# Moving the sample tokens' expert dot products from the expert-product phase into the output phase of the PEER layer, with GELU, weighting and weighted sums rescheduled

A Trainium2 kernel in raw Bass, reviewed for correctness before it was run.

## The reference

~~~python
import math
import jax, jax.numpy as jnp
from jax import lax
import numpy as np
D_MODEL = 1024
BATCH = 1
SEQ = 256
DEPTH = 2
DEC_BATCH = 8
DEC_SEQ = 4
PAST_LEN = 2048
PAGE_SIZE = 128
N_MIXERS = 2
N_A_LAYERS = (DEPTH + 1) // 2
N_B_LAYERS = DEPTH // 2
S5_GROUP = 16
S5_GROUPS = D_MODEL // S5_GROUP
S5_STATE = 64
S5_DT_MIN = 1e-3
S5_DT_MAX = 1e-1
HG_EXPAND = 128
HG_HEADS = D_MODEL // HG_EXPAND
HG_DK = HG_EXPAND
HG_FDIM = HG_HEADS * HG_DK
HG_DV = D_MODEL // HG_HEADS
HG_CHUNK = 64
PEER_HEADS = 8
PEER_NKEYS = 128
PEER_EXPERTS = PEER_NKEYS * PEER_NKEYS
PEER_TOPK = 16
PEER_DKEY = 256
PEER_HALF = PEER_DKEY // 2
PEER_BLOCK = 256
RMS_EPS = 1e-6
kernel_name = "hybrid_s5_hgrn2_peer_step"
F32 = jnp.float32
def _rmsnorm(x, w):
    xf = x.astype(F32)
    y = xf * lax.rsqrt(jnp.mean(xf * xf, axis=-1, keepdims=True) + RMS_EPS)
    return (y * w.astype(F32)).astype(x.dtype)
def _complex_affine_combine(e1, e2):
    a1r, a1i, b1r, b1i = e1
    a2r, a2i, b2r, b2i = e2
    return (a1r * a2r - a1i * a2i,
            a1r * a2i + a1i * a2r,
            a2r * b1r - a2i * b1i + b2r,
            a2r * b1i + a2i * b1r + b2i)
def _s5_mixer(h, s0_re, s0_im, lam_re, lam_im, log_dt, b_re, b_im, c_re, c_im, d, w_glu):
    nb, L, _ = h.shape
    u = h.astype(F32).reshape(nb, L, S5_GROUPS, S5_GROUP)
    lr = jnp.minimum(lam_re.astype(F32), -1e-4)
    li = lam_im.astype(F32)
    dt = jnp.exp(log_dt.astype(F32))[:, None]
    mag = jnp.exp(lr * dt)
    ang = li * dt
    ab_re = mag * jnp.cos(ang)
    ab_im = mag * jnp.sin(ang)
    den = lr * lr + li * li
    nr = ab_re - 1.0
    zr = (nr * lr + ab_im * li) / den
    zi = (ab_im * lr - nr * li) / den
    br = b_re.astype(F32)
    bi = b_im.astype(F32)
    bb_re = zr[..., None] * br - zi[..., None] * bi
    bb_im = zr[..., None] * bi + zi[..., None] * br
    bu_re = jnp.einsum('blgh,gph->lbgp', u, bb_re)
    bu_im = jnp.einsum('blgh,gph->lbgp', u, bb_im)
    a_re = jnp.broadcast_to(ab_re[None, None], (L, 1, S5_GROUPS, S5_STATE))
    a_im = jnp.broadcast_to(ab_im[None, None], (L, 1, S5_GROUPS, S5_STATE))
    acr, aci, sr, si = lax.associative_scan(_complex_affine_combine, (a_re, a_im, bu_re, bu_im), axis=0)
    s0r = s0_re.astype(F32)[None]
    s0i = s0_im.astype(F32)[None]
    st_re = sr + acr * s0r - aci * s0i
    st_im = si + acr * s0i + aci * s0r
    y = (jnp.einsum('lbgp,ghp->blgh', st_re, c_re.astype(F32))
         - jnp.einsum('lbgp,ghp->blgh', st_im, c_im.astype(F32))
         + d.astype(F32).reshape(S5_GROUPS, S5_GROUP) * u)
    y = jax.nn.gelu(y.reshape(nb, L, D_MODEL), approximate=False).astype(h.dtype)
    z = y @ w_glu
    out = z[..., :D_MODEL] * jax.nn.sigmoid(z[..., D_MODEL:])
    return out, st_re[-1].astype(s0_re.dtype), st_im[-1].astype(s0_im.dtype)
def _gla_chunked(q, k, v, logf, S0):
    nb, L, H, DK = q.shape
    C = math.gcd(L, HG_CHUNK)
    NC = L // C
    def to_chunks(t):
        return t.reshape(nb, NC, C, H, t.shape[-1]).transpose(1, 0, 3, 2, 4)
    qc, kc, vc, lc = to_chunks(q), to_chunks(k), to_chunks(v), to_chunks(logf)
    b = jnp.cumsum(lc, axis=3)
    b_last = b[:, :, :, C - 1:C, :]
    b_mid = b[:, :, :, C // 2:C // 2 + 1, :]
    scores = jnp.einsum('nbhtk,nbhsk->nbhts', qc * jnp.exp(b - b_mid), kc * jnp.exp(b_mid - b))
    causal = jnp.tril(jnp.ones((C, C), dtype=bool))
    scores = jnp.where(causal, scores, 0.0)
    o_intra = jnp.einsum('nbhts,nbhsv->nbhtv', scores, vc)
    q_inter = qc * jnp.exp(b)
    kv = jnp.einsum('nbhsk,nbhsv->nbhkv', kc * jnp.exp(b_last - b), vc)
    decay = jnp.exp(b_last[:, :, :, 0, :])
    def step(S, xs):
        qi, dec, kvi = xs
        o = jnp.einsum('bhtk,bhkv->bhtv', qi, S)
        return dec[..., None] * S + kvi, o
    S_last, o_inter = lax.scan(step, S0, (q_inter, decay, kv))
    o = (o_intra + o_inter).transpose(1, 0, 3, 2, 4).reshape(nb, L, H, v.shape[-1])
    return o, S_last
def _hgrn2_mixer(h, S0, w_in, lb, norm_w, w_out):
    nb, L, _ = h.shape
    proj = h @ w_in
    q, fz, iv, g = jnp.split(proj, [HG_FDIM, 2 * HG_FDIM, 2 * HG_FDIM + D_MODEL], axis=-1)
    q = jax.nn.silu(q.astype(F32)).reshape(nb, L, HG_HEADS, HG_DK)
    fz = fz.astype(F32).reshape(nb, L, HG_HEADS, HG_DK)
    lbh = lb.astype(F32).reshape(HG_HEADS, HG_DK)
    logf = jnp.logaddexp(jnp.log(lbh), jnp.log1p(-lbh) + jax.nn.log_sigmoid(fz))
    k = (1.0 - lbh) * jax.nn.sigmoid(-fz)
    v = iv.astype(F32).reshape(nb, L, HG_HEADS, HG_DV)
    o, S_last = _gla_chunked(q, k, v, logf, S0.astype(F32))
    o = o * lax.rsqrt(jnp.mean(o * o, axis=-1, keepdims=True) + RMS_EPS)
    o = o * norm_w.astype(F32) * jax.nn.silu(g.astype(F32).reshape(nb, L, HG_HEADS, HG_DV))
    out = o.reshape(nb, L, D_MODEL).astype(h.dtype) @ w_out
    return out, S_last.astype(S0.dtype)
def _peer_ffn(h, w_q, keys1, keys2, u_tab, v_tab):
    nb, L, D = h.shape
    T = nb * L
    x = h.reshape(T, D)
    q = (x @ w_q).astype(F32).reshape(T, PEER_HEADS, PEER_DKEY)
    s1 = jnp.einsum('thd,nd->thn', q[..., :PEER_HALF], keys1.astype(F32))
    s2 = jnp.einsum('thd,nd->thn', q[..., PEER_HALF:], keys2.astype(F32))
    v1, i1 = lax.top_k(s1, PEER_TOPK)
    v2, i2 = lax.top_k(s2, PEER_TOPK)
    cand = (v1[..., :, None] + v2[..., None, :]).reshape(T, PEER_HEADS, PEER_TOPK * PEER_TOPK)
    cidx = (i1[..., :, None] * PEER_NKEYS + i2[..., None, :]).reshape(T, PEER_HEADS, PEER_TOPK * PEER_TOPK)
    sc, pos = lax.top_k(cand, PEER_TOPK)
    idx = jnp.take_along_axis(cidx, pos, axis=-1).reshape(T, PEER_HEADS * PEER_TOPK)
    gate = jax.nn.softmax(sc, axis=-1).reshape(T, PEER_HEADS * PEER_TOPK).astype(x.dtype)
    blk = min(PEER_BLOCK, T)
    nblk = -(-T // blk)
    pad = nblk * blk - T
    xb = jnp.pad(x, ((0, pad), (0, 0))).reshape(nblk, blk, D)
    ib = jnp.pad(idx, ((0, pad), (0, 0))).reshape(nblk, blk, PEER_HEADS * PEER_TOPK)
    gb = jnp.pad(gate, ((0, pad), (0, 0))).reshape(nblk, blk, PEER_HEADS * PEER_TOPK)
    def block(args):
        xi, ii, gi = args
        act = jax.nn.gelu(jnp.einsum('tkd,td->tk', u_tab[ii], xi), approximate=False) * gi
        return jnp.einsum('tk,tkd->td', act, v_tab[ii])
    out = lax.map(block, (xb, ib, gb)).reshape(nblk * blk, D)[:T]
    return out.reshape(nb, L, D)
def _trunk(x, s5_re, s5_im, s_hg, norm_mix, norm_ffn, norm_final, s5_lambda_re, s5_lambda_im,
           s5_log_dt, s5_b_re, s5_b_im, s5_c_re, s5_c_im, s5_d, s5_w_glu, hg_w_in, hg_lower_bounds,
           hg_norm_w, hg_w_out, peer_w_q, peer_keys1, peer_keys2, peer_u, peer_v):
    lb_all = jnp.cumsum(jax.nn.softmax(hg_lower_bounds.astype(F32), axis=0), axis=0)
    lb_all = lb_all - lb_all[0:1]
    new_re, new_im, new_hg = [], [], []
    for i in range(DEPTH):
        h = _rmsnorm(x, norm_mix[i])
        j = i // N_MIXERS
        if i % N_MIXERS == 0:
            y, sr, si = _s5_mixer(h, s5_re[j], s5_im[j], s5_lambda_re[j], s5_lambda_im[j], s5_log_dt[j],
                                  s5_b_re[j], s5_b_im[j], s5_c_re[j], s5_c_im[j], s5_d[j], s5_w_glu[j])
            new_re.append(sr)
            new_im.append(si)
        else:
            y, S = _hgrn2_mixer(h, s_hg[j], hg_w_in[j], lb_all[i], hg_norm_w[j], hg_w_out[j])
            new_hg.append(S)
        x = x + y
        x = x + _peer_ffn(_rmsnorm(x, norm_ffn[i]), peer_w_q[i], peer_keys1[i], peer_keys2[i],
                          peer_u[i], peer_v[i])
    return _rmsnorm(x, norm_final), jnp.stack(new_re), jnp.stack(new_im), jnp.stack(new_hg)
def setup_inputs(seed: int = 0) -> dict:
    key = jax.random.key(seed)
    ks = jax.random.split(key, 26)
    def nrm(k, shape, s):
        return jax.random.normal(k, shape, F32) * s
    n_idx = jnp.arange(S5_STATE, dtype=F32)
    g_shape = (N_A_LAYERS, S5_GROUPS, S5_STATE)
    return {
        "x_prompt": nrm(ks[0], (BATCH, SEQ, D_MODEL), 1.0),
        "x_sample": nrm(ks[1], (DEC_BATCH, DEC_SEQ, D_MODEL), 1.0),
        "state_s5_re": nrm(ks[2], (N_A_LAYERS, DEC_BATCH, S5_GROUPS, S5_STATE), 0.1),
        "state_s5_im": nrm(ks[3], (N_A_LAYERS, DEC_BATCH, S5_GROUPS, S5_STATE), 0.1),
        "state_hgrn": nrm(ks[4], (N_B_LAYERS, DEC_BATCH, HG_HEADS, HG_DK, HG_DV), 0.5),
        "norm_mix": 1.0 + nrm(ks[5], (DEPTH, D_MODEL), 0.01),
        "norm_ffn": 1.0 + nrm(ks[6], (DEPTH, D_MODEL), 0.01),
        "norm_final": 1.0 + nrm(ks[7], (D_MODEL,), 0.01),
        "s5_lambda_re": -0.5 + nrm(ks[8], g_shape, 0.01),
        "s5_lambda_im": math.pi * n_idx + nrm(ks[9], g_shape, 0.01),
        "s5_log_dt": jax.random.uniform(ks[10], (N_A_LAYERS, S5_GROUPS), F32,
                                        math.log(S5_DT_MIN), math.log(S5_DT_MAX)),
        "s5_b_re": nrm(ks[11], (N_A_LAYERS, S5_GROUPS, S5_STATE, S5_GROUP), (2 * S5_GROUP) ** -0.5),
        "s5_b_im": nrm(ks[12], (N_A_LAYERS, S5_GROUPS, S5_STATE, S5_GROUP), (2 * S5_GROUP) ** -0.5),
        "s5_c_re": nrm(ks[13], (N_A_LAYERS, S5_GROUPS, S5_GROUP, S5_STATE), S5_STATE ** -0.5),
        "s5_c_im": nrm(ks[14], (N_A_LAYERS, S5_GROUPS, S5_GROUP, S5_STATE), S5_STATE ** -0.5),
        "s5_d": nrm(ks[15], (N_A_LAYERS, D_MODEL), 1.0),
        "s5_w_glu": nrm(ks[16], (N_A_LAYERS, D_MODEL, 2 * D_MODEL), D_MODEL ** -0.5),
        "hg_w_in": nrm(ks[17], (N_B_LAYERS, D_MODEL, 2 * HG_FDIM + 2 * D_MODEL), D_MODEL ** -0.5),
        "hg_lower_bounds": nrm(ks[18], (DEPTH, HG_FDIM), 0.1),
        "hg_norm_w": 1.0 + nrm(ks[19], (N_B_LAYERS, HG_DV), 0.01),
        "hg_w_out": nrm(ks[20], (N_B_LAYERS, D_MODEL, D_MODEL), D_MODEL ** -0.5),
        "peer_w_q": nrm(ks[21], (DEPTH, D_MODEL, PEER_HEADS * PEER_DKEY), D_MODEL ** -0.5),
        "peer_keys1": nrm(ks[22], (DEPTH, PEER_NKEYS, PEER_HALF), PEER_HALF ** -0.5),
        "peer_keys2": nrm(ks[23], (DEPTH, PEER_NKEYS, PEER_HALF), PEER_HALF ** -0.5),
        "peer_u": nrm(ks[24], (DEPTH, PEER_EXPERTS, D_MODEL), D_MODEL ** -0.5),
        "peer_v": nrm(ks[25], (DEPTH, PEER_EXPERTS, D_MODEL), PEER_HEADS ** -0.5),
    }
def reference(x_prompt, x_sample, state_s5_re, state_s5_im, state_hgrn, norm_mix, norm_ffn, norm_final,
              s5_lambda_re, s5_lambda_im, s5_log_dt, s5_b_re, s5_b_im, s5_c_re, s5_c_im, s5_d, s5_w_glu,
              hg_w_in, hg_lower_bounds, hg_norm_w, hg_w_out, peer_w_q, peer_keys1, peer_keys2, peer_u, peer_v):
    nbp = x_prompt.shape[0]
    z_s5 = jnp.zeros((N_A_LAYERS, nbp, S5_GROUPS, S5_STATE), state_s5_re.dtype)
    z_hg = jnp.zeros((N_B_LAYERS, nbp, HG_HEADS, HG_DK, HG_DV), state_hgrn.dtype)
    y_prompt, s5_re_p, s5_im_p, hg_p = _trunk(
        x_prompt, z_s5, z_s5, z_hg, norm_mix, norm_ffn, norm_final, s5_lambda_re, s5_lambda_im,
        s5_log_dt, s5_b_re, s5_b_im, s5_c_re, s5_c_im, s5_d, s5_w_glu, hg_w_in, hg_lower_bounds,
        hg_norm_w, hg_w_out, peer_w_q, peer_keys1, peer_keys2, peer_u, peer_v)
    y_sample, s5_re_s, s5_im_s, hg_s = _trunk(
        x_sample, state_s5_re, state_s5_im, state_hgrn, norm_mix, norm_ffn, norm_final, s5_lambda_re,
        s5_lambda_im, s5_log_dt, s5_b_re, s5_b_im, s5_c_re, s5_c_im, s5_d, s5_w_glu, hg_w_in,
        hg_lower_bounds, hg_norm_w, hg_w_out, peer_w_q, peer_keys1, peer_keys2, peer_u, peer_v)
    return (y_prompt, y_sample, s5_re_p, s5_im_p, hg_p, s5_re_s, s5_im_s, hg_s)
_drawn_inputs = setup_inputs
def setup_inputs(seed=0):
    import zlib
    import numpy as np
    out = dict(_drawn_inputs(seed))
    spreads = {}
    factors = {}
    for name, (base, spread) in spreads.items():
        noise = np.random.default_rng([zlib.crc32(name.encode()), seed]).standard_normal(out[name].shape)
        drawn = base * np.exp(spread * noise) if base else spread * noise
        out[name] = __import__('jax').numpy.asarray(drawn.astype(out[name].dtype))
    for name, factor in factors.items():
        out[name] = (out[name] * factor).astype(out[name].dtype)
    return out
~~~

## The kernel before

This version passed the check below.

Parts that the change does not touch are left out, as marked.

~~~python
from contextlib import ExitStack
import numpy as np
import concourse.bass as bass
from concourse import mybir
F32 = mybir.dt.float32
F16 = mybir.dt.float16
I32 = mybir.dt.int32
U32 = mybir.dt.uint32
ACT = mybir.ActivationFunctionType
ALU = mybir.AluOpType
AX = mybir.AxisListType
ds = bass.ds
P = 128
D = 1024
KC = D // P
TP, NB, LS = 256, 8, 4
TS = NB * LS
T = TP + TS
TILES = [(0, P), (P, P), (2 * P, TS)]
PAIRS = 32
GH = 16
QC = 4
HH = 8
CH = 64
NCH = TP // CH
PH, NK, TK = 8, 128, 16
RECTS = [(0, 1, 16), (1, 1, 8), (2, 2, 5), (4, 4, 3), (8, 8, 1)]
NC_ = sum(r * c for _, r, c in RECTS)
GT = 8
RING = 4
BLK = KC * P
EPS = 1e-6
F_LEAST = 2.0 ** -64
LOWEST = -3.0e38
SC = 16.0
UNSC = 1.0 / (SC * SC)
UA = 28
SEGMENTS = [("glu", 16), ("wq0", 16), ("ua0", UA), ("ub0", NK - UA), ("v0", NK), ("win", 32), ("wout", 8),
# ... lines 39 to 43 left out
BY_POOL = {"wq0", "ua0", "wq1", "ua1", "win"}
# ... lines 45 to 48 left out
N_BLOCKS = dict(SEGMENTS)
QH = PH // 4
SLOTS = QH * TK
BUFS = 3
class Count:
# ... lines 54 to 67 left out
    def leave(self, trips):
        assert self.n - self.start == self.per, (self.n - self.start, self.per)
        self.n, self.loop = self.start + trips * self.per, None
def build(nc, t_in, t_out):
    with ExitStack() as ctx:
        def sb(name, shape, dt=F32):
            return ctx.enter_context(nc.sbuf_tensor(name, shape, dt))
        def sem(name):
            return ctx.enter_context(nc.semaphore(name))
        big = sb("big", [P, NK * T])
        TAIL = NK * TP
# ... lines 79 to 108 left out
        ps = ctx.enter_context(nc.psum_tensor("ps", [P, 8, 512], F32))
# ... lines 110 to 154 left out
        HALF = BLK // 2
# ... lines 156 to 187 left out
        def split_pool(g, name):
            with g.Fori(0, N_BLOCKS[name] // RING) as i:
                for k in range(RING):
                    split_lo(g, name, i, k)
        def per_block(eng, name, split, post, a=0, b=None, ahead=0, following=()):
            trips = N_BLOCKS[name] // RING
            b = trips if b is None else b
            def body(i, first, last):
                for k in range(RING):
                    if split and not (last and k >= 2):
                        split(eng, name, i, k + 2)
                    elif split and k - 2 < len(following):
                        split(eng, following[k - 2], 0, k - 2)
                    post(i, k, first)
            if split and a == 0:
                for k in range(ahead, 2):
                    split(eng, name, 0, k)
            if a == 0:
                body(0, True, trips == 1)
                a = 1
            end = b - 1 if b == trips else b
            if a + 1 == end:
                body(a, False, False)
            elif a < end:
                with eng.Fori(a, end) as i:
                    body(i, False, False)
# ... lines 214 to 220 left out
        def project(pe, name, wait_bank, after=None, a=0, b=None, inputs=None, n=T):
            def post(i, k, first):
# ... lines 223 to 231 left out
                if after:
                    after(i, k, first)
            per_block(pe, name, None, post, a, b)
        def high_part(c):
            return nc.scalar.activation(hs[:, 0, c, :], hT[:, c, :], ACT.Copy, scale=SC)
# ... lines 237 to 239 left out
        def x_chunk(eng, k, c):
            if k == 0:
                eng.wait_ge(s_x, 16)
            elif k == 1:
                eng.wait_ge(glu_x, c + 1)
            elif k == 3:
                eng.wait_ge(hg_x, c + 1)
            else:
# ... lines 248 to 250 left out
        def norm_bank(k):
            return ps[:, 6 if k in (2, 4) else 0, 0:T]
        def norm_act(act, k, following=None):
            nc.scalar.activation(small[:, 176 + k:177 + k], epsc[:, 0:1], ACT.Sqrt)
            for c in range(KC):
# ... lines 256 to 258 left out
            nc.scalar.activation(std[:, :], norm_bank(k), ACT.Sqrt, bias=epsc[:, 0:1],
                                 scale=1.0 / D).then_inc(norm_std, 1)
            if following:
                split_hi(act, following, 0, 1)
            if 0 < k < 4:
                for c in range(KC):
# ... lines 265 to 286 left out
        ST = bg(0, 2 * PAIRS * T).rearrange("p (r q t) -> p r q t", r=2, q=PAIRS)
        TMPW = 2 * PAIRS * T
        DIAG = QC * (P + 2 * GH)
        TAB = [bg(TMPW + 8192 * k, 8192).rearrange("p (r q t) -> p r q t", r=2, q=PAIRS) for k in range(2)]
# ... lines 291 to 313 left out
        zx = s5_take(4 * PAIRS).rearrange("p (m q) -> p m q", m=4)
        assert w0 <= 34816
        par = shared[:, 0:16 * PAIRS].rearrange("p (n q) -> p n q", n=16)
        dcol = sb("dcol", [P, KC])
        PR = {n: par[:, i, :] for i, n in enumerate(
# ... lines 319 to 355 left out
        def s5_params_dve(v, cnt):
            tt, ts = nc.vector.tensor_tensor, nc.vector.tensor_scalar
            L = cnt.link
# ... lines 359 to 364 left out
            A, M, S = ALU.add, ALU.mult, ALU.subtract
# ... lines 366 to 417 left out
        HQ = PAIRS // 2
        AG = 7
        AQ = 2 * AG
        NARROW, WIDE, LEVELS = 4, 6, 8
# ... lines 422 to 428 left out
        def s5_table_dve(v, cnt):
            tt = nc.vector.tensor_tensor
            L = cnt.link
# ... lines 432 to 438 left out
            for lev in range(LEVELS):
# ... lines 440 to 445 left out
                else:
# ... lines 447 to 457 left out
                    v.wait_ge(s5_tab_mul, tab_mul_before(lev + 1))
                    table_sums(nc.vector, q, w, lambda ins: ins.then_inc(s5_tab_addv, 1))
                if lev < LEVELS - 1:
                    cnt.add(tt(PR["t0"], cs[0], cs[0], ALU.mult))
# ... lines 462 to 513 left out
        def s5_pairs_pool(g):
# ... lines 515 to 529 left out
            def body(i, first, last):
                for k in range(8):
                    add_in(i, k, first)
                    if k:
                        mul_out(i, k - 1, first)
                    elif not first:
                        mul_out(i - 1, 7, False)
            s5_trips(g, body)
            mul_out(3, 7, False)
        def s5_pairs_pe(pe):
# ... lines 540 to 564 left out
            def body(i, first, last):
                for k in range(8):
# ... lines 567 to 577 left out
                    if k >= 3:
                        c_products(i, k - 3, first)
                    elif not first:
                        c_products(i - 1, 5 + k, False)
                    if k in (1, 2):
                        transposes(i, 1, first, k - 1)
                    elif k in (5, 6) and not last:
                        transposes(i + 1, 0, False, k - 5)
            s5_trips(pe, body)
# ... lines 587 to 589 left out
        def s5_pairs_act(act):
# ... lines 591 to 609 left out
            def body(i, first, last):
                for k in range(8):
# ... lines 612 to 616 left out
                    if k >= 2:
                        end_of(i, k - 2)
                    elif not first:
                        end_of(i - 1, 6 + k)
                    nxt = (i, 1, first) if x == 0 else (i + 1, 0, False)
                    if q == 0 and not (x and last):
                        fill_b(*nxt)
                    elif q == 1:
                        if not first:
                            act.wait_ge(s5_cs, i * 8 + 4 * x - 4)
                        elif x == 0:
                            act.wait_ge(s5_zc, 2)
                        fill_diag(cdiag[x][:, 0:2, :], craw, i * 2 + x, s5_dc)
                        fill_diag(cdiag[x][:, 2:3, :], craw[:, 0:1, :], i * 2 + x, s5_dc, scale=-1.0)
                    elif q == 3 and not (x and last):
                        copy_b(*nxt)
            s5_trips(act, body)
            end_of(3, 6)
            end_of(3, 7)
        def s5_pairs_dve(v, cnt):
# ... lines 637 to 665 left out
            def body(i, first, last):
                for k in range(8):
                    mul_in(i, k, first)
                    if k:
                        scan_out(i, k - 1, first)
                    elif not first:
                        scan_out(i - 1, 7, False)
                    if k % QC == 0 and not first:
# ... lines 674 to 754 left out
            for c in range(KC):
                act.wait_ge(s5_g, c + 1)
                high_part(c).then_inc(hs_hi, 1)
        sig = [bg(TMPW + T * k, T) for k in range(2)]
        gated = [bg(TMPW + 2 * T + T * k, T) for k in range(2)]
        glu_sig = sem("glu_sig")
        glu_mul = sem("glu_mul")
        glu_x = sem("glu_x")
        def glu_pe(pe):
            pe.wait_ge(s5_min, 2 * PAIRS)
            def free(i, k, first):
                if k % 2 == 0 and not first:
                    pe.wait_ge(glu_mul, i * 2 + k // 2 - 1)
            project(pe, "glu", free, inputs=0)
        def glu_act(act):
            act.wait_ge(s5_y, KC)
            def post(i, k, first):
                if k % 2:
                    m = k // 2
                    block_used(act, "glu", i, k)
                    if not first:
                        act.wait_ge(glu_mul, i * 2 + m - 1)
                    nc.scalar.activation(sig[m], zbank(k), ACT.Sigmoid, scale=UNSC).then_inc(glu_sig, 1)
            per_block(act, "glu", split_hi, post, ahead=2, following=["wq0"])
        def glu_dve(v):
            for c in range(KC):
                v.wait_ge(hs_hi, c + 1)
                low_part(c).then_inc(hs_lo, 1)
            def post(i, k, first):
                if k % 2:
                    m = k // 2
                    v.wait_ge(glu_sig, i * 2 + m + 1)
                    if not first:
                        v.wait_ge(glu_x, i * 2 + m - 1)
                    nc.vector.scalar_tensor_tensor(out=gated[m], in0=zbank(k - 1), scalar=UNSC, in1=sig[m],
                                                   op0=ALU.mult, op1=ALU.mult).then_inc(glu_mul, 1)
                    v.wait_ge(glu_mul, i * 2 + m + 1)
                    x = xT[:, ds(i * 2 + m, 1), :].rearrange("p o t -> p (o t)")
                    nc.vector.tensor_tensor(x, x, gated[m], ALU.add).then_inc(glu_x, 1)
            per_block(v, "glu", split_lo, post, ahead=2)
            v.wait_ge(glu_x, KC)
            v.sem_inc(x_ready, 1)
        act3 = big[:, 0:TAIL].rearrange("p (j t) -> p j t", j=NK)
        GROUPS = TP // GT
        UBT = (NK - UA) // RING
        G0 = 1
        GA = UA + G0 * RING
        TRIPS, PER = 3, 4
        BODIES = GROUPS // PER
        SPOTS = [0, 3, 6, 9]
        FETCH = [2, 5, 8, 11]
        assert G0 + BODIES * TRIPS == UBT and PER * BODIES == GROUPS and len(FETCH) * BODIES == SLOTS
        o = UA * TP
        def take(n, dt=None):
            nonlocal o
            a = bg(o, n)
            o += n
            return a.bitcast(dt) if dt else a
        NS = 2 * NK
        HEADS = [PH, PH, QH]
        score = take(2 * PH * NS).rearrange("p (b n) -> p b n", b=2 * PH)
        score_s = take(2 * QH * NK).rearrange("p (q f n) -> p q f n", q=QH, f=2)
        def ranked(dt=None):
            return [take(2 * h * TK, dt).rearrange("p (f h k) -> p f h k", f=2, h=h) for h in HEADS]
        def chosen():
            return [take(h * TK).rearrange("p (h k) -> p h k", h=h) for h in HEADS]
        ksp = take(2 * NK).bitcast(F16).rearrange("p (f n k) -> p f n k", f=2, n=2)
        val = ranked()
        idu = ranked(U32)
        idh = take(PH * (TK + 2)).bitcast(F16).rearrange("p (f h k) -> p f h k", f=2, h=PH)
        rest = [take(NK) for _ in range(2)]
        cand = take(PH * NC_).rearrange("p (h n) -> p h n", h=PH)
        rest2 = [take(NC_) for _ in range(2)]
        sc = chosen()
        gate = chosen()
        posu = take(P, U32).rearrange("p (h k) -> p h k", h=PH)
        pos2 = take(P).bitcast(F16).rearrange("p (n d) -> p n d", d=2)
        col2 = take(P).bitcast(F16).rearrange("p (n d) -> p n d", d=2)
        key_steps = take(PH * TK // 2).bitcast(F16).rearrange("p (h k) -> p h k", h=PH)
        row_start = take(P)
        past = take(P * TK // 2).bitcast(F16)
        here = take(P * TK // 2).bitcast(F16)
        picked = [take(P * TK // 2).bitcast(F16) for _ in range(3)]
        e12 = [take(2 * h * TK).rearrange("p (f n) -> p f n", f=2) for h in HEADS]
        efl = take(2 * SLOTS).rearrange("p (f n) -> p f n", f=2)
        sm = take(3 * PH).rearrange("p (j h) -> p j h", j=3)
        rs = take(3 * PH).rearrange("p (j h) -> p j h", j=3)
        assert o <= TAIL
        zs, gs, ws = (small[:, SLOTS * k:SLOTS * (k + 1)] for k in range(3))
        row_u, row_v = (small[:, SLOTS * k:SLOTS * (k + 1)].bitcast(U32) for k in (3, 4))
        acc = xrep
        pq = [sem(f"peer_q{L}") for L in range(2)]
        pkh = [sem(f"peer_key_hi{L}") for L in range(2)]
        pkl = [sem(f"peer_key_lo{L}") for L in range(2)]
        pql = [sem(f"peer_q_lo{L}") for L in range(2)]
        pss = [sem(f"peer_scores_out{L}") for L in range(2)]
        psc = [sem(f"peer_scores{L}") for L in range(2)]
        pge = [sem(f"peer_gelu{L}") for L in range(2)]
        psh = [sem(f"peer_shift{L}") for L in range(2)]
        pex = [sem(f"peer_exp{L}") for L in range(2)]
        pgt = [sem(f"peer_gate{L}") for L in range(2)]
        ptr = [sem(f"peer_tr{L}") for L in range(2)]
# ... lines 857 to 877 left out
        def peer_query_pe(pe, L):
# ... lines 879 to 902 left out
            def after(i, k, first):
                if k:
                    scores(i, k - 1, first)
                elif first:
                    turn_x()
                else:
                    scores(i - 1, 3, False)
            for trip in range(4):
                project(pe, f"wq{L}", lambda i, k, first: None if first else pe.wait_ge(pq[L], i * 8 + 2 * k - 6), after,
                        trip, trip + 1, inputs=(1, 4)[L])
            scores(3, 3, False)
        def peer_query_act(act, L):
# ... lines 915 to 926 left out
            def post(i, k, first):
# ... lines 928 to 936 left out
                if k:
                    scores_out(i, k - 1)
                elif not first:
                    scores_out(i - 1, 3)
            for trip in range(4):
                per_block(act, f"wq{L}", split_hi, post, trip, trip + 1, ahead=2, following=[f"ua{L}"] * 2)
            scores_out(3, 3)
        def peer_query_pool(g, L):
            def post(i, k, first):
# ... lines 946 to 948 left out
                nc.gpsimd.tensor_tensor(qsp[k % 2][:, 1, :], q16[k % 2], qsp[k % 2][:, 0, :],
                                        ALU.subtract).then_inc(pql[L], 1)
            per_block(g, f"wq{L}", split_lo, post)
        def states_out(eng, L):
            for o_ in ((out_s5,), (out_hgp, out_hgs))[L]:
# ... lines 954 to 991 left out
        def peer_pairs_dve(v, cnt, L):
            vv = nc.vector
            L_ = cnt.link
# ... lines 995 to 1055 left out
        def peer_softmax_dve(v, cnt, L):
            vv = nc.vector
            L_ = cnt.link
# ... lines 1059 to 1066 left out
        def peer_gates_dve(v, cnt, L):
# ... lines 1068 to 1070 left out
            for m, dst in enumerate((i1d, i2d)):
                vv.tensor_copy(dst, ps[:, m, 0:TP, None].to_broadcast(twice)).then_inc(ptc[L], 1)
            g = ps[:, 2, 0:TP].rearrange("p (q t) -> p q t", t=GT)[:, :, :, None].to_broadcast([P, GROUPS, GT, 2])
            cnt.link(vv.tensor_scalar(gates[:, :, 0], g, SC, None, ALU.mult))
            vv.scalar_tensor_tensor(out=gates[:, :, 1], in0=g, scalar=SC, in1=gates[:, :, 0], op0=ALU.mult,
# ... lines 1076 to 1096 left out
        def peer_u_act(act, L, part, a=0, b=None):
# ... lines 1098 to 1100 left out
            def post(i, k, first):
                block_used(act, f"{part}{L}", i, k)
                nc.scalar.activation(act3[:, ds(i * RING + (off + k), 1), :].rearrange("p o t -> p (o t)"), zbank(k, TP),
                                     ACT.Gelu, scale=UNSC).then_inc(pge[L], 1)
            per_block(act, f"{part}{L}", split_hi, post, a, b, ahead=2,
                      following=[f"ub{L}" if part == "ua" else f"v{L}"] * 2)
        def peer_u_dve(v, L, a=0, b=None):
            per_block(v, f"ub{L}", split_lo, lambda i, k, first: None, a, b)
        def fetch_pool(g, L, a, b):
            if a == 0:
# ... lines 1111 to 1113 left out
            for n in range(a, b):
                if n >= BUFS:
                    g.wait_ge(taken, 2 * SLOTS * L + n - BUFS + 1)
                table, idx = (t_in[f"rows{L}"], row_u) if n < SLOTS else \
                    (t_in[f"v{L}"].rearrange("j i d -> (j i) d"), row_v)
                nc.gpsimd.indirect_dma_start(rows[n % BUFS], None, table, bass.IndirectOffsetOnAxis(
                    ap=idx[:, n % SLOTS:n % SLOTS + 1], axis=0)).then_inc(fetched[n % BUFS], 16)
        def row_here(v, L, n):
            before = sum(m % BUFS == n % BUFS for m in range(2 * SLOTS))
            v.wait_ge(fetched[n % BUFS], 16 * (L * before + n // BUFS + 1))
        def dot_dve(v, L, n):
            row_here(v, L, n)
            r = rows[n % BUFS]
            nc.vector.tensor_tensor_reduce(r, r, xrep, 1.0, 0.0, ALU.mult, ALU.add,
                                           zs[:, n:n + 1]).then_inc(taken, 1)
        def sample_gelu_act(act, L):
            act.wait_ge(taken, 2 * SLOTS * L + SLOTS)
            nc.scalar.activation(zs, zs, ACT.Gelu).then_inc(pzg, 1)
        def sample_weights_dve(v, L):
            v.wait_ge(pzg, L + 1)
            nc.vector.tensor_tensor(ws, zs, gs, ALU.mult).then_inc(psw, 1)
            v.wait_ge(psw, L + 1)
        def sum_dve(v, L, n):
            row_here(v, L, SLOTS + n)
            r, w = rows[(SLOTS + n) % BUFS], ws[:, n:n + 1]
            v.wait_ge(taken, 2 * SLOTS * L + SLOTS + n)
            if n == 0:
                ins = nc.vector.tensor_scalar(acc, r, w, None, ALU.mult)
# ... lines 1142 to 1144 left out
        def sample_out_pe(pe, L):
            pe.wait_ge(taken, 2 * SLOTS * L + 2 * SLOTS)
            pe.wait_ge(pge[L], NK)
            for c in range(KC):
# ... lines 1149 to 1151 left out
        def g_bodies(eng, body, ahead):
            body(0, True, False)
            with eng.Fori(1, BODIES - ahead) as d:
                body(d, False, False)
            if ahead:
                body(BODIES - 1, False, True)
        def trip_of(d, kk):
            return d * TRIPS + (G0 + kk // RING), kk % RING
        def group_of(kk):
            return SPOTS.index(kk) if kk in SPOTS else None
        def tokens_of(d, q):
            return ds(d * (PER * GT) + q * GT, GT)
        def peer_ones_pool(g, L):
            g.wait_ge(ptr[L], 6)
            nc.gpsimd.memset(act3[:, GA:NK, :].rearrange("p j t -> p (j t)"), 1.0).then_inc(pone[L], 1)
        def peer_ug_pe(pe, L):
            name = f"ub{L}"
            def block(d, kk):
                i, k = trip_of(d, kk)
                pe.wait_ge(pge[L], i * RING + (UA + k - 3))
                for c in range(KC):
# ... lines 1173 to 1177 left out
            def group(d, q, first):
                if first and q == 0:
                    pe.wait_ge(ptc[L], 3)
                if not (first and q < 2):
                    pe.wait_ge(pmul[L], d * PER + (q - 1))
                pe.wait_ge(poh[L], d * PER + (q + 1))
                for s in range(GT):
                    out = ps[:, 2 * (q % 2) + s // 4, (s % 4) * NK:(s % 4 + 1) * NK]
# ... lines 1186 to 1189 left out
            def body(d, first, last):
                for kk in range(TRIPS * RING):
                    block(d, kk)
                    q = group_of(kk)
                    if q is not None:
                        group(d, q, first)
            g_bodies(pe, body, 0)
        def peer_ug_act(act, L):
            name = f"ub{L}"
            def body(d, first, last):
                for kk in range(TRIPS * RING):
                    i, k = trip_of(d, kk)
                    if not (last and kk >= TRIPS * RING - 2):
                        split_hi(act, name, i, k + 2)
                    else:
                        split_hi(act, f"v{L}", 0, kk - (TRIPS * RING - 2))
                    block_used(act, name, i, k)
                    nc.scalar.activation(zbank(k, TP), zbank(k, TP), ACT.Gelu, scale=UNSC).then_inc(pgl[L], 1)
            g_bodies(act, body, 1)
        def peer_ug_dve(v, L):
# ... lines 1210 to 1214 left out
            def equal(d, q, first):
                if not (first and q < 2):
                    v.wait_ge(pG[L], d * PER + (q - 1))
                iota = paired(iota_h[:, None, :].to_broadcast([P, GT, NK]))
                for dst, src, done in ((hot1[q % 2], i1d, pe1), (hot2, i2d, pe2)):
                    if dst is hot2 and not (first and q == 0):
                        v.wait_ge(poh[L], d * PER + q)
                    vv.tensor_tensor(paired(dst), iota, src[:, tokens_of(d, q), None, :].to_broadcast(pair),
                                     ALU.is_equal).then_inc(done[L], 1)
            def weigh(d, q, first):
                if not (first and q == 0):
                    v.wait_ge(pG[L], d * PER + q)
                v.wait_ge(pe1[L], d * PER + (q + 1))
                v.wait_ge(pe2[L], d * PER + (q + 1))
                n, nq = (d, q) if q < PER else (d + 1, q - PER)
                gate = gates[:, ds(n * PER + nq, 1)].rearrange("p o f t d -> p (o f t) d")
                for f in range(2):
                    ins = vv.tensor_tensor(paired(hot2g[:, f]), paired(hot2),
                                           gate[:, f * GT:(f + 1) * GT, None, :].to_broadcast(pair), ALU.mult)
                ins.then_inc(poh[L], 1)
            def mul(d, q, first):
                v.wait_ge(pG[L], d * PER + (q + 1))
                a = act3[:, :, tokens_of(d, q)]
                vv.tensor_tensor(a, a, ps[:, 2 * (q % 2):2 * (q % 2) + 2, :].rearrange("p b (s j) -> p j (b s)", j=NK),
                                 ALU.mult).then_inc(pmul[L], 1)
            def times_gelu(d, kk):
                i, k = trip_of(d, kk)
                v.wait_ge(pgl[L], d * (TRIPS * RING) + (kk + 1))
                a = act3[:, ds(i * RING + (UA + k), 1), :].rearrange("p o t -> p (o t)")
                vv.tensor_tensor(a, a, zbank(k, TP), ALU.mult).then_inc(pge[L], 1)
            def body(d, first, last):
                for kk in range(TRIPS * RING):
                    i, k = trip_of(d, kk)
                    if not (last and kk >= TRIPS * RING - 2):
                        split_lo_whole(v, name, i, k + 2)
                    q = group_of(kk)
                    more = q is not None and not (last and q == PER - 1)
                    if more:
                        equal(d, q + 1, first)
                    if kk:
                        v.wait_ge(pmul[L], d * PER + sum(s_ < kk for s_ in SPOTS))
                        times_gelu(d, kk - 1)
                    elif not first:
                        v.wait_ge(pmul[L], d * PER)
                        times_gelu(d - 1, TRIPS * RING - 1)
                    if q is not None:
                        v.wait_ge(pge[L], d * (TRIPS * RING) + (GA + kk))
                        mul(d, q, first)
                    if more:
                        weigh(d, q + 1, first)
                    if kk in FETCH:
                        dot_dve(v, L, d * len(FETCH) + FETCH.index(kk))
            v.wait_ge(ptc[L], 3)
            equal(0, 0, True)
            weigh(0, 0, True)
            v.wait_ge(pone[L], 1)
            v.wait_ge(pge[L], GA)
            for d in range(BODIES):
                body(d, d == 0, d == BODIES - 1)
            v.wait_ge(pmul[L], GROUPS)
            times_gelu(BODIES - 1, TRIPS * RING - 1)
        def peer_v_pe(pe, L):
            def post(i, k, first):
                pe.wait_ge(pal[L], i * RING + k + 1)
                hi, lo = asp[:, k % 2, 0, :], asp[:, k % 2, 1, :]
                for c in range(KC):
                    if c % 4 == 0:
                        lo_half_done(pe, f"v{L}", i, k, c // 4)
                    mm = three_passes(ps[:, c // 2, c % 2 * TP:(c % 2 + 1) * TP], k % 2, c, hi, lo,
                                      first and k == 0 and c % 2 == 0, False, skip_group_check=True)
                    if c % 4 == 3:
                        mm.then_inc(used, 1)
            per_block(pe, f"v{L}", None, post, 0, NK // RING - 1)
            sample_out_pe(pe, L)
            per_block(pe, f"v{L}", None, post, NK // RING - 1, NK // RING)
        def act_block(i, k):
            i, k = (i, k) if k < RING else (i + 1, k - RING)
            return act3[:, ds(i * RING + k, 1), :].rearrange("p o t -> p (o t)")
        def peer_v_act(act, L):
            act.wait_ge(pmul[L], GROUPS)
            act.wait_ge(pge[L], NK)
            sample_gelu_act(act, L)
            def split(act, name, i, k):
                if name != f"v{L}":
                    split_hi(act, name, i, k)
                    return
                if not (isinstance(i, int) and i == 0 and k < 2):
                    split_hi(act, name, i, k)
                nc.scalar.activation(asp[:, k % 2, 0, :], act_block(i, k), ACT.Copy).then_inc(pah[L], 1)
            per_block(act, f"v{L}", split, lambda i, k, first: None, following=["win"] if L == 0 else [])
        def peer_v_dve(v, L):
            v.wait_ge(pmul[L], GROUPS)
            v.wait_ge(pge[L], NK)
            def split(b):
                i, k = divmod(b, RING)
                split_lo(v, f"v{L}", i, k)
                v.wait_ge(pah[L], b + 1)
                nc.vector.tensor_tensor(asp[:, k % 2, 1, :], act_block(i, k), asp[:, k % 2, 0, :],
                                        ALU.subtract).then_inc(pal[L], 1)
            sums = {6 + n * 7 // 2: n for n in range(SLOTS)}
            for b in range(2):
                split(b)
            for b in range(NK):
                if b + 2 < NK:
                    split(b + 2)
                if b == 4:
                    sample_weights_dve(v, L)
                if b in sums:
                    sum_dve(v, L, sums[b])
        def peer_x_dve(v, L):
            v.wait_ge(pso, L + 1)
            x = xT[:, :, TP:T]
            nc.vector.tensor_tensor(x, x, ps[:, 4, 0:KC * TS].rearrange("p (c t) -> p c t", c=KC),
                                    ALU.add).then_inc(pacc[L], 1)
            v.wait_ge(used, 2 * (FIRST[f"v{L}"] + NK))
            for c in range(KC):
                x = xT[:, c, 0:TP]
                nc.vector.scalar_tensor_tensor(out=x, in0=ps[:, c // 2, c % 2 * TP:(c % 2 + 1) * TP], scalar=UNSC,
                                               in1=x, op0=ALU.mult, op1=ALU.add).then_inc(pacc[L], 1)
            v.wait_ge(pacc[L], KC + 1)
            v.sem_inc(x_ready, 1)
        U = KC * T
        def unit(k):
            return bg(U * k, U)
        def h3(a):
            return a.rearrange("p (h t) -> p h t", h=HH)
        Bc, K_, Q_, VT, GS, QM, QI, KM, KD, D1 = (unit(k) for k in range(10))
        CU = bg(U * 10, U)
        vtok = [bg(1024 * j, 1024) for j in range(3)]
        ktok = [bg(3072 + 1024 * j, 1024) for j in range(3)]
        sall = [bg(U * 10 + 1024 * c, 1024).rearrange("p (h v) -> p h v", h=HH) for c in range(NCH)]
        ss = bg(U * 10 + 4096, 8192).rearrange("p (h b v) -> p h b v", h=HH, b=NB)
        smask = bg(U * 10 + 4096 + 8192, TS)
        bmask = bg(U * 10 + 4096 + 8192 + TS, NB)
        pmask = bg(U * 10 + 4096 + 8192 + TS + NB, P)
        pp = [bg(U * 9 + 1024 * j, 1024 if j < 2 else 256).rearrange("p (h t) -> p h t", h=HH) for j in range(3)]
        vb = [bg(U * 8 + 1024 * k, 1024).rearrange("p (b v) -> p b v", b=NB) for k in range(2)]
        O_ = unit(3)
        ssp = [[bg(U * 5 + 1024 * k + 512 * f, 512).bitcast(F16).rearrange("p (b v) -> p b v", b=NB)
                for f in range(2)] for k in range(2)]
        qds = bg(U * 5 + 2048, HH * TS).bitcast(F16).rearrange("p (f h t) -> p f h t", f=2, h=HH)
        sq = [bg(U * 7 + T * k, T) for k in range(2)]
        spread_h = bg(U * 7 + 2 * T, HH * P).rearrange("p (h m) -> p h m", h=HH)
        carry = shared[:, 0:T]
        lbr = sb("lbr", [P, 2, KC])
        lb, oml = (small[:, 8 * k:8 * k + 8] for k in range(2))
        lt = [small[:, 16 + 8 * k:24 + 8 * k] for k in range(4)]
        dec = small[:, 64:64 + 12 * HH].rearrange("p (h c) -> p h c", h=HH)
        sum_h = small[:, 160:160 + 2 * HH - 1]
        rstd_h = bg(U * 7 + 2 * T + HH * P, T)[0:HH, :]
        nwv = sb("nwv", [P, 1])
        hg_in = sem("hg_in")
        hg_s0 = sem("hg_s0")
        hg_lbm = sem("hg_lbm")
        hg_lbe = sem("hg_lbe")
        hg_mask = sem("hg_mask")
        hg_ev = sem("hg_evac")
        hg_f = sem("hg_f")
        hg_log = sem("hg_log")
# ... lines 1374 to 1424 left out
        N_MASK = 10
# ... lines 1426 to 1447 left out
        def hg_in_pe(pe):
            project(pe, "win", lambda i, k, first: None if first else pe.wait_ge(hg_ev, i * 4 + k - 3),
                    inputs=2)
        def hg_evac_act(act, trip, fns):
            def post(i, k, first):
                block_used(act, "win", i, k)
                for dst, fn, scale in fns:
                    ins = nc.scalar.activation(h3(dst)[:, (4 * trip + k) % HH, :],
                                               zbank(k), fn, scale=scale * UNSC)
                ins.then_inc(hg_ev, 1)
            per_block(act, "win", split_hi, post, trip, trip + 1, ahead=2)
        def hg_act(act):
            act.wait_ge(x_ready, 2)
# ... lines 1461 to 1514 left out
            for c in range(KC):
                act.wait_ge(hg_h, c + 1)
                high_part(c).then_inc(hs_hi, 1)
            per_block(act, "wout", split_hi, lambda i, k, first: None, ahead=2, following=["wq1"])
        def hg_dve(v, cnt):
            vv = nc.vector
# ... lines 1521 to 1626 left out
            def post(i, k, first):
                block_used(v, "wout", i, k)
                x = xT[:, ds(i * 4 + k, 1), :].rearrange("p o t -> p (o t)")
                vv.scalar_tensor_tensor(out=x, in0=zbank(k), scalar=UNSC, in1=x, op0=ALU.mult,
                                        op1=ALU.add).then_inc(hg_x, 1)
            per_block(v, "wout", split_lo, post, ahead=2)
            v.wait_ge(hg_x, 8)
            v.sem_inc(x_ready, 1)
        def hg_pe(pe):
# ... lines 1636 to 1714 left out
            pe.wait_ge(hg_h, HH)
            project(pe, "wout", lambda i, k, first: None if first else pe.wait_ge(hg_x, i * 4 + k - 3), inputs=3)
        @block.sync
        def _(sp):
# ... lines 1719 to 1739 left out
        def _(g):
# ... lines 1741 to 1765 left out
            peer_ones_pool(g, 0)
            fetch_pool(g, 0, BUFS, 2 * SLOTS)
            g.wait_ge(x_ready, 2)
            g.dma_start(ss.rearrange("p h b v -> p (h b v)"), t_in["hgs0"]).then_inc(hg_s0, 16)
            split_pool(g, "win")
            hg_masks_pool(g)
            g.wait_ge(hg_S, 4)
# ... lines 1773 to 1778 left out
            peer_ones_pool(g, 1)
            fetch_pool(g, 1, BUFS, 2 * SLOTS)
            g.wait_ge(out_s5, 16)
            g.wait_ge(out_hgp, 16)
            g.wait_ge(out_hgs, 16)
        @block.tensor
        def _(pe):
# ... lines 1786 to 1790 left out
            for L in range(2):
# ... lines 1792 to 1795 left out
                peer_u_pe(pe, L, "ua", 6, 7)
                peer_u_pe(pe, L, "ub", 0, G0)
                peer_ug_pe(pe, L)
                peer_v_pe(pe, L)
# ... lines 1800 to 1804 left out
        def _(act):
# ... lines 1806 to 1811 left out
            for L in range(2):
# ... lines 1813 to 1816 left out
                peer_u_act(act, L, "ua", 5, 7)
                peer_u_act(act, L, "ub", 0, G0)
                peer_ug_act(act, L)
                peer_v_act(act, L)
                norm_act(act, 2 * L + 2, "win" if L == 0 else None)
                if L == 0:
                    hg_lb_act(act)
                    hg_act(act)
        @block.vector
        def _(v):
# ... lines 1827 to 1835 left out
            for L in range(2):
# ... lines 1837 to 1840 left out
                peer_gates_dve(v, cnt, L)
                peer_u_dve(v, L, 0, G0)
                peer_ug_dve(v, L)
                peer_v_dve(v, L)
# ... lines 1845 to 1849 left out
def host_layout(i):
# ... lines 1851 to 1861 left out
    glu = cols(f["s5_w_glu"][0])
    win = cols(f["hg_w_in"][0])
    r = {
        "xT": c(x.reshape(T, KC, P).transpose(2, 1, 0)),
# ... lines 1866 to 1880 left out
        "glu": c(glu.reshape(2, KC, P, BLK).transpose(1, 0, 2, 3).reshape(16, P, BLK)),
        "win": c(np.concatenate([win[8:16], win[0:8], win[16:24], win[24:32]])),
        "wout": c(cols(f["hg_w_out"][0])),
    }
# ... lines 1885 to 1891 left out
OUTS = {"y": (P, KC, T), "s5f": (P, 2 * PAIRS * 9), "hgp": (P, HH * P), "hgs": (P, HH * NB * P)}
def kernel(**inputs):
# ... lines 1894 to 1897 left out
    t_in = {k: nc.dram_tensor("in_" + k, a.shape, mybir.dt.from_np(a.dtype), kind="ExternalInput").ap()
            for k, a in arrays.items()}
    t_out = {k: nc.dram_tensor("out_" + k, s, F32, kind="ExternalOutput").ap() for k, s in OUTS.items()}
# ... lines 1901 to 1909 left out
~~~

## The change

The per-row dot products for the sample tokens leave the busy `peer_ug_dve` bodies and are spread over the first 64 blocks of `peer_v_dve`, one every second block. ScalarE now runs the sample GELU after 17 trips of the `v` splits, by which time all 32 dots should be ready. VectorE forms the weights at block 72 and spreads the 32 weighted row sums over the following blocks at two per three blocks, so that they finish before TensorE turns the result in ahead of its last trip.

~~~diff
--- before.py
+++ after.py
@@ -801,10 +801,9 @@
         GA = UA + G0 * RING
         TRIPS, PER = 3, 4
         BODIES = GROUPS // PER
         SPOTS = [0, 3, 6, 9]
-        FETCH = [2, 5, 8, 11]
-        assert G0 + BODIES * TRIPS == UBT and PER * BODIES == GROUPS and len(FETCH) * BODIES == SLOTS
+        assert G0 + BODIES * TRIPS == UBT and PER * BODIES == GROUPS
         o = UA * TP
         def take(n, dt=None):
             nonlocal o
             a = bg(o, n)
@@ -1261,10 +1260,8 @@
                         v.wait_ge(pge[L], d * (TRIPS * RING) + (GA + kk))
                         mul(d, q, first)
                     if more:
                         weigh(d, q + 1, first)
-                    if kk in FETCH:
-                        dot_dve(v, L, d * len(FETCH) + FETCH.index(kk))
             v.wait_ge(ptc[L], 3)
             equal(0, 0, True)
             weigh(0, 0, True)
             v.wait_ge(pone[L], 1)
@@ -1292,17 +1289,19 @@
             return act3[:, ds(i * RING + k, 1), :].rearrange("p o t -> p (o t)")
         def peer_v_act(act, L):
             act.wait_ge(pmul[L], GROUPS)
             act.wait_ge(pge[L], NK)
-            sample_gelu_act(act, L)
             def split(act, name, i, k):
                 if name != f"v{L}":
                     split_hi(act, name, i, k)
                     return
                 if not (isinstance(i, int) and i == 0 and k < 2):
                     split_hi(act, name, i, k)
                 nc.scalar.activation(asp[:, k % 2, 0, :], act_block(i, k), ACT.Copy).then_inc(pah[L], 1)
-            per_block(act, f"v{L}", split, lambda i, k, first: None, following=["win"] if L == 0 else [])
+            none = lambda i, k, first: None
+            per_block(act, f"v{L}", split, none, 0, 17)
+            sample_gelu_act(act, L)
+            per_block(act, f"v{L}", split, none, 17, following=["win"] if L == 0 else [])
         def peer_v_dve(v, L):
             v.wait_ge(pmul[L], GROUPS)
             v.wait_ge(pge[L], NK)
             def split(b):
@@ -1310,18 +1309,21 @@
                 split_lo(v, f"v{L}", i, k)
                 v.wait_ge(pah[L], b + 1)
                 nc.vector.tensor_tensor(asp[:, k % 2, 1, :], act_block(i, k), asp[:, k % 2, 0, :],
                                         ALU.subtract).then_inc(pal[L], 1)
-            sums = {6 + n * 7 // 2: n for n in range(SLOTS)}
             for b in range(2):
                 split(b)
             for b in range(NK):
                 if b + 2 < NK:
                     split(b + 2)
-                if b == 4:
+                if b < 2 * SLOTS:
+                    if b % 2:
+                        dot_dve(v, L, b // 2)
+                elif b == 72:
                     sample_weights_dve(v, L)
-                if b in sums:
-                    sum_dve(v, L, sums[b])
+                n = (b - 73) * 2 // 3
+                if 73 + n * 3 // 2 == b and 0 <= n < SLOTS:
+                    sum_dve(v, L, n)
         def peer_x_dve(v, L):
             v.wait_ge(pso, L + 1)
             x = xT[:, :, TP:T]
             nc.vector.tensor_tensor(x, x, ps[:, 4, 0:KC * TS].rearrange("p (c t) -> p c t", c=KC),
~~~

## The check

The check is the build for the chip, then a run in the instruction-level simulator with its race detector on. The run must end, and the outputs must be finite and agree with the reference within bounds. The ways it can end:

A. it passes
B. a data race: two accesses to the same memory (SBUF, PSUM or DRAM) that nothing orders, a PSUM bank conflict among them
C. a semaphore race: a wait that different increments can meet, or an increment or clear that is not ordered with a wait and can change what the wait sees
D. deadlock or hang: instructions wait on each other for ever, whether the build finds the cycle, the simulator stops, or the run times out
E. NaN or inf turns up in an output or on the way
F. wrong values: finite, but they differ from the reference by more than the check allows
G. a read of memory that was never written or still holds another tile's data, or an access out of bounds
H. the build refuses the kernel: no space, an operand or instruction that the hardware rules do not allow, or a check of the builder such as low-precision accumulation
I. the chip stops the program with an error

## The review, before the run

With `QH = 2` and `TK = 16`, `SLOTS` is 32. `v` has 128 blocks in 32 trips, and `BUFS` is 3. All figures below are for L = 0.

**Dots.** `if b < 2 * SLOTS: if b % 2: dot_dve(v, L, b // 2)` emits n = 0..31 at b = 1, 3, ..., 63, each exactly once. `row_here` counts per buffer as before. Pool reuses a buffer only behind `g.wait_ge(taken, ... + n - BUFS + 1)`. Removing the dots from the ug phase leaves Pool blocked at fetch 3 until the v phase, and no other Pool work is needed in between. Safe.

**ScalarE split in two.** `per_block(..., 0, 17)` splits blocks 0 and 1, then each trip splits two ahead, so it ends at block 69. `sample_gelu_act` then waits for `taken >= 32`. VectorE reaches dot 31 at b = 63, having needed only `pah >= 66`, and 70 are available. There is no cycle. The second call starts at trip 17 with block 70, and none is skipped or repeated. The first-two-blocks exception still fires only for the constant `i == 0`.

**Weights.** `sample_weights_dve` at b = 72 comes after split(74), which needs ScalarE past the GELU, and the GELU needs only the dots. `zs` is ordered by `taken` and `pzg`, and `ws` by `psw`. Safe.

**`xrep` as `acc`.** Sum 0 overwrites it after `v.wait_ge(taken, ... + SLOTS + n)` with n = 0, so after all dots. Safe.

**Sums.** This is the place that deserves the least trust. The old dictionary `{6 + n * 7 // 2: n ...}` mapped forwards and could not lose an n. The new code inverts the schedule: `n = (b - 73) * 2 // 3`, then tests `73 + n * 3 // 2 == b`. Both divisions round down, so the inverse is not exact. With m = b - 73:

- m = 0: n = 0, forward 0, emitted.
- m = 1: n = 2 // 3 = 0, forward 0, not 1, nothing emitted. Sum 1 belongs here.
- m = 2: n = 1, forward 1, not 2, nothing.
- m = 3: n = 2, forward 3, emitted.
- m = 4: n = 2, forward 3, nothing. Sum 3 belongs here.
- m = 5: n = 3, forward 4, nothing.
- m = 6: n = 4, forward 6, emitted.

The pattern repeats with period three. Every even n is emitted and every odd n is lost, so there are 16 sums instead of 32.

**Consequence for the waits.** `sum_dve` waits for `taken >= 32 + n` before it runs. The 32 dots and sum 0 bring `taken` to 33; the hidden end of `sum_dve` must increment by one per sum for the old chain to work. The next emitted sum is n = 2 at b = 76, and it waits for 34.

Its row is no obstacle: fetch 34 needs only `taken >= 32`. Only VectorE's dots and sums raise `taken`, and VectorE is the engine waiting, so it never moves again.

By then split(78) is done and `pal` is 79. TensorE stops at block 79, which needs 80. Pool stops at fetch 36, which needs `taken >= 34`. ScalarE runs out of free split slots.

Even without that wait, `sample_out_pe` needs `taken >= 64` and 48 is the most it could reach.

**Other matters.** If all sums had been emitted, the last would fall at b = 119, ahead of TensorE's wait after block 123, so the planned schedule fits. PSUM regions are unchanged: `v` accumulates in banks 0 to 3 and the sample output lies in bank 4. The dropped `FETCH` has no use left in the visible code. No new operand shape or dtype appears. Wrong values from the missing rows cannot be seen, because the run never reaches an output that depends on them.

Chances: A 2, B 1, C 1, D 93, E 0, F 2, G 0, H 1, I 0.

Forecast: D

## The result

The version deadlocked.

~~~text
DeadlockException: Deadlock detected!
simulate(): machine quiescent with 16 timeline(s) still parked — deadlock:
  core 0 I-10461: parked on SemWait { wait: SyncWait { sync_type: semaphore, id: 108, ant_name: Some("used"), wait_mode: sem_ge_reg, wait_value: None, wait_reg: Some("Activation_tmp_10458") }, receive_overhead_ns: 8 }
  core 0 I-10463: parked on DeviceAcquire { device: Engine { engine: Activation, component: WAIT_STAGE }, role: OTHER, parts: DeviceParts { mask: 65535, mode: 0 } }
  core 0 I-1349: parked on SemWait { wait: SyncWait { sync_type: semaphore, id: 210, ant_name: Some("peer_rows_taken"), wait_mode: sem_ge_imm, wait_value: Some(34), wait_reg: None }, receive_overhead_ns: 8 }
  core 0 I-15183: parked on SemWait { wait: SyncWait { sync_type: semaphore, id: 210, ant_name: Some("peer_rows_taken"), wait_mode: sem_ge_imm, wait_value: Some(34), wait_reg: None }, receive_overhead_ns: 7 }
  core 0 I-15185: parked on DeviceAcquire { device: Engine { engine: DVE, component: WAIT_STAGE }, role: OTHER, parts: DeviceParts { mask: 65535, mode: 0 } }
  core 0 I-15187: parked on DeviceAcquire { device: Engine { engine: DVE, component: WAIT_STAGE }, role: OTHER, parts: DeviceParts { mask: 65535, mode: 0 } }
  core 0 I-15189: parked on DeviceAcquire { device: Engine { engine: DVE, component: WAIT_STAGE }, role: OTHER, parts: DeviceParts { mask: 65535, mode: 0 } }
  core 0 I-15191: parked on DeviceAcquire { device: Engine { engine: DVE, component: WAIT_STAGE }, role: OTHER, parts: DeviceParts { mask: 65535, mode: 0 } }
  core 0 I-15193: parked on DeviceAcquire { device: Engine { engine: DVE, component: WAIT_STAGE }, role: OTHER, parts: DeviceParts { mask: 65535, mode: 0 } }
  core 0 I-15195: parked on DeviceAcquire { device: Engine { engine: DVE, component: WAIT_STAGE }, role: OTHER, parts: DeviceParts { mask: 65535, mode: 0 } }
  core 0 I-15197: parked on DeviceAcquire { device: Engine { engine: DVE, component: WAIT_STAGE }, role: OTHER, parts: DeviceParts { mask: 65535, mode: 0 } }
  core 0 I-15199: parked on DeviceAcquire { device: Engine { engine: DVE, component: WAIT_STAGE }, role: OTHER, parts: DeviceParts { mask: 65535, mode: 0 } }
  core 0 I-18246: parked on SemWait { wait: SyncWait { sync_type: semaphore, id: 106, ant_name: Some("lo_dve"), wait_mode: sem_ge_reg, wait_value: None, wait_reg: Some("SP_tmp_352") }, receive_overhead_ns: 0 }
  core 0 I-5081: parked on SemWait { wait: SyncWait { sync_type: semaphore, id: 214, ant_name: Some("peer_act_lo0"), wait_mode: sem_ge_reg, wait_value: None, wait_reg: Some("PE_tmp_5077") }, receive_overhead_ns: 12 }
[cut]
~~~

## The repair

A later version passed the same check. Against the failing version:

~~~diff
--- before.py
+++ after.py
@@ -1304,31 +1304,31 @@
         def peer_v_dve(v, L):
             v.wait_ge(pmul[L], GROUPS)
             v.wait_ge(pge[L], NK)
             def split(b):
                 i, k = divmod(b, RING)
                 split_lo(v, f"v{L}", i, k)
                 v.wait_ge(pah[L], b + 1)
                 nc.vector.tensor_tensor(asp[:, k % 2, 1, :], act_block(i, k), asp[:, k % 2, 0, :],
                                         ALU.subtract).then_inc(pal[L], 1)
+            sums = {73 + n * 3 // 2: n for n in range(SLOTS)}
             for b in range(2):
                 split(b)
             for b in range(NK):
                 if b + 2 < NK:
                     split(b + 2)
                 if b < 2 * SLOTS:
                     if b % 2:
                         dot_dve(v, L, b // 2)
                 elif b == 72:
                     sample_weights_dve(v, L)
-                n = (b - 73) * 2 // 3
-                if 73 + n * 3 // 2 == b and 0 <= n < SLOTS:
-                    sum_dve(v, L, n)
+                if b in sums:
+                    sum_dve(v, L, sums[b])
         def peer_x_dve(v, L):
             v.wait_ge(pso, L + 1)
             x = xT[:, :, TP:T]
             nc.vector.tensor_tensor(x, x, ps[:, 4, 0:KC * TS].rearrange("p (c t) -> p c t", c=KC),
                                     ALU.add).then_inc(pacc[L], 1)
             v.wait_ge(used, 2 * (FIRST[f"v{L}"] + NK))
             for c in range(KC):
                 x = xT[:, c, 0:TP]
                 nc.vector.scalar_tensor_tensor(out=x, in0=ps[:, c // 2, c % 2 * TP:(c % 2 + 1) * TP], scalar=UNSC,
~~~

## Which parts matter

Each of these was run through the same check:

- only the part of the repair at lines 1313 to 1313 (from `for b in range(2):`) of the failing version: deadlocked, as before

## Why

The fault is in the schedule of the weighted sums in `peer_v_dve`:

`n = (b - 73) * 2 // 3`
`if 73 + n * 3 // 2 == b and 0 <= n < SLOTS:`

The second line holds the intended place of sum n. The first line tries to invert it, but both divisions round down. With m = b - 73:

- m = 0 gives n = 0, which maps back to 0. Sum 0 is emitted at b = 73.
- m = 1 gives n = 0, which maps back to 0, not 1. Sum 1 should stand here, at b = 74, and nothing is emitted.
- m = 2 gives n = 1, which maps back to 1, not 2. Nothing is emitted.
- m = 3 gives n = 2, which maps back to 3. Sum 2 is emitted at b = 76.

The pattern repeats every three blocks. All 16 even sums are emitted and all 16 odd sums are lost.

`sum_dve` waits with `v.wait_ge(taken, 2 * SLOTS * L + SLOTS + n)`. For L = 0 the 32 dots bring `taken` to 32 and sum 0 to 33. That a sum increments by one sits in lines left out, but the passing chain of waits requires it. Sum 2 then waits for 34.

In VectorE's code order the increment that would supply 34 belongs to sum 1, between sum 0 and sum 2, and it was never emitted. Every later increment of `taken` stands behind this wait in the same program. The root is therefore a wait with no supplier ahead of it in its own program, not a ring of engines. The others then stop one after another.

The message agrees:

- I-15183 is parked on `peer_rows_taken` with value 34. I-15185 to I-15199 are queued at the DVE wait stage, so it is read as VectorE's sum 2.
- I-1349 is parked on the same value. Its engine is not named, but Pool's `g.wait_ge(taken, 2 * SLOTS * L + n - BUFS + 1)` gives 34 for n = 36.
- TensorE is parked on `peer_act_lo0`. The last split before sum 2 is `split(78)`, so `pal` is 79 and block 79 needs 80. The wait is by register, so the value is not printed.
- ScalarE is parked on `used`, which TensorE raises, and another timeline, with an SP register, on `lo_dve`. Their wait lines are left out above.

The repair builds the forward table `sums = {73 + n * 3 // 2: n for n in range(SLOTS)}` and replaces the inverse and its test with `if b in sums:` and `sum_dve(v, L, sums[b])`. The keys are 32 distinct blocks from 73 to 119, so every sum is emitted once and in order. `taken` reaches 64, which `sample_out_pe` needs before the last trip. This restores missing work and does not loosen any wait, so it is a cure.

The run with only the `sums` line added still deadlocked. That fits, since nothing reads the table until the emission lines change. The emission lines need the table, so the two go together. A one-line alternative is the rounded-up inverse `n = ((b - 73) * 2 + 2) // 3` (not run).

The moved dots, the split of ScalarE's loop around the GELU and the removal of `FETCH` are not part of the fault. The repaired version keeps them and passes.

## On a chip

It would hang on a chip as well: VectorE would wait for a `taken` value that no instruction ahead of the wait supplies, and the later increments stand behind it. The Trainium skill's page "Debugging Trainium Hangs" names unsatisfiable semaphore waits as a kernel-level cause of hangs, and the code shows this one; no run on a chip is shown.

## The review in hindsight

The review was right in letter and cause. The deciding step was to evaluate the two-line schedule block by block: "m = 1: n = 2 // 3 = 0, forward 0, not 1, nothing emitted. Sum 1 belongs here." From there it carried the semaphore count forward and predicted the wait for 34 by both VectorE and Pool, which are the two values printed in the message.

It also predicted TensorE's stop on `pal` and ScalarE's stop behind it. Its remark that the schedule would fit if every sum were emitted, with the last at b = 119, is borne out by the repaired version, which uses those places.

It relied on the increment inside the left-out end of `sum_dve` and said so. No real flaw shows.

## What to carry to other kernels

When a table that maps items to loop steps is replaced by an inverse formula with floor division, evaluate it over at least one full period and count the emitted items: two roundings down need not be inverses. Building the map forwards from the items avoids the inverse, but check that the keys are distinct, inside the loop and in the order that the waits need. Where each item waits for the count left by the one before, a single lost item leaves the next wait one count short; if nothing else can raise the count, the engine stops there, and the engines that depend on it stop in turn.
